# Hybrid recurrent and softmax attention layer with cross attention and feed-forward

A Trainium2 kernel in Tile, and a series of changes to it. Each change is traced through the code, then its result is given.

The kernel runs one layer over 1024 tokens: two kinds of attention heads, an output projection, cross attention to 256 memory positions, and a squared-ReLU feed-forward part. Every fp32 operand of the large matmuls is split into a high and a low F32R part, and `mm3` adds three TensorE products of these in a PSUM bank. The first feed-forward product uses seven block products per weight pair in place of eight, with the block sums of the weights formed by `left_up` and the job order given by `jobs`. ScalarE, VectorE and GpSimd do the splits, activations and sums, while DMAs move weights and intermediates between DRAM and tagged SBUF slots. Semaphores come from the tracked reads and writes of each tile, and a tile gets a slot when the tag has one free.

## The inputs

The reference program's inputs, by name, type and shape:

~~~text
x: float32 [1, 1024, 1024]
mem: float32 [1, 256, 1024]
ln1: float32 [1, 1024]
w_in: float32 [1, 1024, 3600]
ml_conv_w: float32 [1, 4, 1024]
ml_conv_b: float32 [1, 1024]
ml_b_i: float32 [1, 4]
ml_b_f: float32 [1, 4]
ml_norm: float32 [1, 512]
fx_b_f: float32 [1, 8]
w_out: float32 [1, 1024, 1024]
ln_x: float32 [1, 1024]
ln_mem: float32 [1, 1024]
w_xq: float32 [1, 1024, 1024]
w_xkv: float32 [1, 1024, 2048]
w_xo: float32 [1, 1024, 1024]
ln2: float32 [1, 1024]
w_ff1: float32 [1, 1024, 4096]
w_ff2: float32 [1, 4096, 1024]
ln_f: float32 [1024]
~~~

## The kernel

This version passes the check below. Parts that the changes do not touch are left out, as marked.

~~~python
from contextlib import ExitStack, contextmanager
import numpy as np
import concourse.bass as bass
import concourse.tile as tile
from concourse import mybir
from concourse._compat import with_exitstack
F32 = mybir.dt.float32
F32R = mybir.dt.float32r
AF = mybir.ActivationFunctionType
ALU = mybir.AluOpType
PSUM = bass.MemoryType.PSUM
DRAM = bass.MemoryType.DRAM
COMPUTE = (mybir.EngineType.PE, mybir.EngineType.Activation, mybir.EngineType.DVE, mybir.EngineType.Pool)
P = 128
T = 1024
TH = 512
D = 1024
KT = D // P
NM = 256
MLH = 4
FXH = 8
FXD = 64
XH = 4
DFF = 4096
KX = 1
CA, CB = {0: (2, 2), 1: (1, 2), 2: (1, 4)}[KX]
EPS = 1e-6
BIG = 1e30
def log1p_poly(degree=11):
    n = 400
    t = np.cos(np.pi * (np.arange(n) + 0.5) / n)
    x = (t + 1) / 2
    c = np.polynomial.chebyshev.Chebyshev.fit(x, np.log1p(x) / x, degree - 1, domain=[0, 1])
    return [float(v) for v in c.convert(kind=np.polynomial.Polynomial).coef[::-1]]
@with_exitstack
def hybrid_layer(ctx: ExitStack, tc: tile.TileContext, a: dict, out: bass.AP):
    nc = tc.nc
    v, s, g = nc.vector, nc.scalar, nc.gpsimd
    pool = ctx.enter_context(tc.tile_pool(name="sb", bufs=1))
    psum = ctx.enter_context(tc.tile_pool(name="ps", bufs=1, space=PSUM))
    dram = ctx.enter_context(tc.tile_pool(name="dr", bufs=1, space=DRAM))
    count = [0]
    def name(tag):
        count[0] += 1
        return f"{tag}_{count[0]}"
    def sb(tag, shape, bufs, dt=F32):
        return pool.tile(shape, dt, tag=tag, name=name(tag), bufs=bufs)
    def act(dt=F32R):
        return sb("act", [P, 8, TH], 7, dt)
    def quarters(dt=F32):
        t = act(dt).rearrange("p (i a) b -> p i (a b)", i=4)
        return [t[:, i] for i in range(4)]
    BUFS = dict(a=1, b=2, c=2, d=2, e=2, f=2, p=2, y=1)
    def w4(shape=(P, 1024), dt=F32):
        t = sb("w4", [P, 1024], 5, dt)[: shape[0]]
        return t.rearrange("p (a b) -> p a b", b=shape[2]) if len(shape) == 3 else t
    def z4():
        return sb("z4", [P, T + 3], 2)
    def w2(tag, n=512, dt=F32, p=P):
        return sb("r_" + tag, [P, 512], BUFS[tag], dt)[:p, :n]
    def col(tag, n=1, bufs=3):
        return sb("c_" + tag, [P, 8], bufs)[:, :n]
    PBUFS = dict(sc=3, mm=1, m2=1, tp=2, ov=1)
    def ps_tile(tag):
        return psum.tile([P, 512], F32, tag=tag, name=name(tag), bufs=PBUFS[tag])
    def sc():
        return ps_tile("sc")
    def tp():
        return ps_tile("tp")
    def ov_():
        return ps_tile("ov")
    turn = [0]
    banks = ["mm", "tp", "m2", "tp"]
    def mm():
        tag = banks[turn[0] % len(banks)]
        turn[0] += 1
        return ps_tile(tag)
    def const(n, shape, dt=F32):
        return pool.tile(shape, dt, tag=n, name=n, bufs=1)
# ... lines 80 to 93 left out
    vec = const("vec", [P, a["vec"].shape[1]])
    def split(hi, lo, src, scale=None):
        if scale is None:
            s.activation(hi, src, AF.Copy)
            return v.tensor_tensor(out=lo, in0=src, in1=hi.bitcast(F32), op=ALU.subtract)
        else:
            s.activation(hi, src, AF.Copy, scale=scale)
            return v.scalar_tensor_tensor(out=lo, in0=src, scalar=scale, in1=hi.bitcast(F32), op0=ALU.mult, op1=ALU.subtract)
# ... lines 102 to 104 left out
    def in_order():
# ... lines 106 to 109 left out
        for i in traced[start:]:
            if i.engine not in COMPUTE:
                continue
            if i.engine in last_of:
                tc.add_manual_dep(
# ... lines 115 to 119 left out
            last_of[i.engine] = i.name
    def rotate(*tags):
        spare[tags] = spare.get(tags, -1) + 1
        return w2(tags[spare[tags] % len(tags)])
    def weights(src, n=1024):
        return weight_parts(weight_load(src, n))
    def weight_load(src, n=1024):
        raw = sb("wr", [P, 1024], 2)[:, :n]
        load(raw, src)
        return raw
    def weight_parts(raw):
        n = raw.shape[1]
        hi = sb("wh", [P, 1024], 3, F32R)[:, :n]
        lo = sb("wl", [P, 1024], 3, F32R)[:, :n]
        split(hi, lo, raw)
        return hi, lo
    def mm3(ps, w, x, first, last, more=False):
        nc.tensor.matmul(ps, w[1], x[0], start=first, stop=False, skip_group_check=more)
        nc.tensor.matmul(ps, w[0], x[1], start=False, stop=False, skip_group_check=more)
        nc.tensor.matmul(ps, w[0], x[0], start=False, stop=last, skip_group_check=more)
    def both(pair, f):
        return f(pair[0]), f(pair[1])
# ... lines 142 to 155 left out
    def spread(ps, cols, n):
        for t in range(n):
            nc.tensor.matmul(ps[:, t * P : (t + 1) * P], cols[:, t : t + 1].broadcast_to([P, P]), ident, start=True, stop=True)
    def sum_cols(ps, src, n):
        for t in range(n):
            nc.tensor.matmul(ps[:, t : t + 1], src[:, t * P : (t + 1) * P], ones, start=True, stop=True)
    def square_sum(acc, x, first, by=s, add=v):
        sq = acc if first else w2("c")[:, : x.shape[-1]]
        if by is s:
            s.activation(sq, x, AF.Square)
        else:
            by.tensor_tensor(out=sq, in0=x, in1=x, op=ALU.mult)
        if not first:
            add.tensor_tensor(out=acc, in0=sq, in1=acc, op=ALU.add)
    def rsqrt_sums(acc, r, nt, parts=1, bank=None, over=None):
        ps = (bank or ov_)()
        for t in range(nt):
            for e in range(parts):
                at = (e * nt + t) * P
                nc.tensor.matmul(ps[:, t : t + 1], acc[:, at : at + P], ones, start=e == 0, stop=e == parts - 1)
        rsqrt_cols(r, ps[:, :nt], 1.0 / D, nt, over)
    def rsqrt_row(acc, r, nt, parts=1, bank=None, over=None):
        rsqrt_sums(acc, r, nt, parts, bank, over)
        rb = (bank or ov_)()
        spread(rb, r, nt)
        return rb[:, : nt * P]
    rowd = dram.tile([4, T], F32, name="rowd")
    def to_row(dst, cols, n, at, bank=None):
        ps = (bank or ov_)()
        nc.tensor.transpose(ps[:n, :P], cols, ident)
        s.activation(dst[:n, :P], ps[:n, :P], AF.Copy)
        load(at.rearrange("o (t q) -> (o t) q", t=n), dst[:n, :P])
        w = min(dst.shape[1], n * P)
        return load(dst, at[:, :w].broadcast_to([P, w]))
    row = const("row", [P, T])
    rcol = const("rcol", [P, 8])
    def proj(w, x, tiles, kn=KT, order=None, into=None):
        wv = both(w, lambda t: t.rearrange("p (k c) -> p k c", k=kn))
        for half, n in order or [(hf, n) for n in range(tiles) for hf in range(2)]:
            ps = mm() if into is None else into
            for k in range(kn):
                mm3(ps, both(wv, lambda t: t[:, k, n * P : (n + 1) * P]), both(x[half], lambda t: t[:, k]), k == 0, k == kn - 1)
            yield n, half, ps
    VEC = {}
# ... lines 200 to 204 left out
    kxd = dram.tile([XH, P, 2, 2, NM], F32, name="kxd")
    vxd = dram.tile([XH, P, 2, 2, NM], F32, name="vxd")
    hmd = dram.tile([P, 2, KT, NM], F32, name="hmd")
# ... lines 208 to 229 left out
    def mv_of(hd, t):
        return mv[hd // 2][:, t, hd % 2 * 256 : hd % 2 * 256 + 256]
    def mv_sink(t, c, ps):
        o = mv[c][:, t].rearrange("p (h e c) -> p h e c", h=2, e=2)
        split(o[:, :, 0], o[:, :, 1], ps.rearrange("p (h c) -> p h c", h=2), rcol[:, t : t + 1])
    def load_x(hf, i):
        for k in range(4 * i, 4 * i + 4):
            load(xs[hf][k], a["x"][:, k, hf * TH : hf * TH + TH])
    def load_x(hf, k):
        load(xs[hf][k], a["x"][:, k, hf * TH : hf * TH + TH])
# ... lines 240 to 250 left out
    GC = 16
    WV = 256 + GC
# ... lines 253 to 255 left out
    def cut_x(hf, k):
        split(h[hf][0][:, k], h[hf][1][:, k], xs[hf][k], vec[:, VEC["ln1"] + k :][:, 0:1])
    def first_values(hf, k, ts):
        w = both(ws[k // 3], lambda z: z[:, k % 3])
        for t in ts:
            mm3(tiles[hf][t], both(h[hf], lambda z: z[:, k, t * P : (t + 1) * P]), w, k == 0, k == KT - 1)
    def cut_w(k):
        w = both(ws[k // 3], lambda z: z[:, k % 3, :256])
        split(*w, raws[k // 4][:, k % 4 * 256 : k % 4 * 256 + 256])
    def cut_gates(i):
        w = both(ws[i], lambda z: z[:, :, 256:])
        split(*w, wg_raw[:, 3 * i : min(3 * i + 3, KT)])
    wide = [w4() for _ in range(3)]
    pairs_ = lambda hf, k: (xa, xb)[hf][:, k - 1 : k + 1].rearrange("p a b -> p (a b)")
    def square_to(t, hf, k):
        s.activation(t, pairs_(hf, k), AF.Square)
    def add_to(t, u):
        return v.tensor_tensor(out=t, in0=t, in1=u, op=ALU.add)
    small = w4()
    GW = 12
    z, e, q, lf = (small[:, i:j].rearrange("p (t c) -> p t c", c=c) for i, j, c in ((0, 128, GC), (128, 224, GW), (224, 320, GW), (320, 416, GW)))
    def first_sink(hf, t):
        ps = tiles[hf][t]
        mv_sink(4 * hf + t, 0, ps[:, :256])
        v.tensor_scalar(out=z[:, 4 * hf + t], in0=ps[:, 256:], scalar1=rcol[:, 4 * hf + t : 4 * hf + t + 1], scalar2=None, op0=ALU.mult)
# ... lines 281 to 322 left out
    def row_first():
        to_row(row, rcol, 8, rowd[0:1])
# ... lines 325 to 340 left out
    rows = dram.tile([MLH, T], F32, name="rows")
    gcol = const("gcol", [P, 8, MLH])
    emc = const("emc", [P, 8, MLH])
    decay = dram.tile([2, 2, GW, T], F32, name="decay")
# ... lines 345 to 376 left out
    def token_major(w_src, sink, cs=(0, 1), between={}):
        for c in cs:
            ws = [both(weights(w_src[c, i]), lambda t: t.rearrange("p (k c) -> p k c", k=4)) for i in range(2)]
            for t in range(8):
# ... lines 381 to 387 left out
                sink(t, c, ps)
    def conv_silu(n, hi, lo):
        w = weights(a["w_in"][n])
        z = z4()
# ... lines 392 to 447 left out
    mix = dram.tile([2, 2, P, KT, TH], F32, name="mix")
    facd = dram.tile([MLH, T], F32, name="facd")
# ... lines 450 to 515 left out
    fqk = dram.tile([2, 2, 4, P, T], F32, name="fqk")
# ... lines 517 to 525 left out
    fvd = dram.tile([FXH, P, 8, 2 * FXD], F32, name="fvd")
    def fv_sink(t, c, ps):
        o = rotate("b", "p", "c").bitcast(F32R).rearrange("p (h e c) -> p h e c", h=4, e=2)
        split(o[:, :, 0], o[:, :, 1], ps.rearrange("p (h c) -> p h c", h=4), rcol[:, t : t + 1])
        load(fvd[4 * c : 4 * c + 4, :, t].rearrange("h p c -> p h c"), o.bitcast(F32).rearrange("p h e c -> p h (e c)"))
    closing = iter(())
    def ml_project(hd):
        qk = quarters(F32R) if hd % 2 else [w4(dt=F32R) for _ in range(4)]
        q, k = qk[:2], qk[2:]
        yk = conv_silu(MLH + hd, *k)
# ... lines 536 to 542 left out
        sums = carry(hd, q, yq, *state)
        og = w4()
        for _, hf, ps in proj(weights(a["w_in"][8 + hd]), h, 1):
            o = og[:, hf * TH : hf * TH + TH]
            v.tensor_tensor(out=o, in0=ps, in1=row[:, hf * TH : hf * TH + TH], op=ALU.mult)
            s.activation(o, o, AF.Tanh, scale=0.5)
        return q, k, og, *sums
# ... lines 550 to 563 left out
    for _ in range(2):
# ... lines 565 to 567 left out
        g.memset(t[0:2, 3].bitcast(F32), 1.0)
        stacks.append(t)
    coming = []
    def fx_load(hd):
        n, e = divmod(hd, 2)
        hs = stacks[hd % 2]
        rng = slice(e * FXD, e * FXD + FXD)
        lo_, up = slice(0, FXD), slice(FXD, P)
        for rows_, i, which, part in ((lo_, 0, 0, 0), (up, 0, 0, 1), (lo_, 1, 1, 0), (up, 1, 1, 0), (up, 2, 0, 0), (up, 3, 1, 1)):
            coming.append((hs[rows_, i], fqk[which, part, n, rng, :]))
        for at_, i, sign in ((0, 2, 0), (32, 3, 1)):
            coming.append((hs[at_ : at_ + 2, i], decay[sign, :, MLH + hd, :]))
    def fx_step():
        if coming:
            dst, src = coming.pop(0)
            load(dst.bitcast(F32), src)
    class Tile:
        def __init__(self, hd, i, pt):
            self.hd, self.i, self.pt = hd, i, pt
            self.wid = (i + 1) * P
            self.parts = [(c0, min(c0 + TH, self.wid)) for c0 in range(0, self.wid, TH)]
            self.mxs, self.dens = col("mx", 2), col("den", 2)
            self.ps = []
        def score(self, e):
# ... lines 592 to 598 left out
            if c1 == self.wid:
                nc.tensor.matmul(sp[:, c1 - c0 - P : c1 - c0], identb, causal, start=False, stop=True)
            self.ps.append(sp[:, : c1 - c0])
        def top(self, e):
            v.tensor_reduce(out=self.mxs[:, e : e + 1], in_=self.ps[e], axis=mybir.AxisListType.X, op=ALU.max, negate=True)
            if e:
                v.tensor_tensor(out=self.mxs[:, 1:2], in0=self.mxs[:, 0:1], in1=self.mxs[:, 1:2], op=ALU.min)
        def exp(self, e):
            s.activation(self.pt[:, slice(*self.parts[e])], self.ps[e], AF.Exp, bias=self.mxs[:, e : e + 1], accum_out=self.dens[:, e : e + 1])
            if e:
                s.activation(self.mxs[:, 0:1], self.mxs[:, 0:1], AF.Exp, bias=self.mxs[:, 1:2], scale=-1.0)
        def scale(self):
            den = self.dens[:, 0:1]
            if len(self.parts) > 1:
                v.scalar_tensor_tensor(out=den, in0=den, scalar=self.mxs[:, 0:1], in1=self.dens[:, 1:2], op0=ALU.mult, op1=ALU.add)
            v.reciprocal(den, den)
            for e, c in enumerate(self.parts):
                x = self.pt[:, slice(*c)]
                g.tensor_scalar(out=x, in0=x, scalar1=den, scalar2=self.mxs[:, 0:1] if e + 1 < len(self.parts) else 1.0, op0=ALU.mult, op1=ALU.mult)
    cut_turn = [0]
    class Values:
        def __init__(self, hd, hf, j, pts, fv, ov):
            self.hd, self.hf, self.j, self.pts, self.fv, self.ov = hd, hf, j, pts, fv, ov
            self.d0 = max(0, j - 4 * hf)
            self.last = j == 4 * hf + 3
        def turn(self):
            self.ps = tp()
            for d in range(self.d0, 4):
                nc.tensor.transpose(self.ps[:, d * P : (d + 1) * P], self.pts[d][:, self.j * P : (self.j + 1) * P], ident)
        def cut(self):
# ... lines 629 to 632 left out
            else:
                t = w4(dt=F32R)
                self.p = t[:, :TH], t[:, TH:]
            ph, pl = self.p
            if self.d0 == 3:
                for t in self.p:
                    g.memset(t[:, 256:384].bitcast(F32), 0.0)
            split(ph[:, c], pl[:, c], self.ps[:, c])
        def add(self):
            c0 = min(self.d0 * P, 256)
            for t in self.p[::-1]:
                nc.tensor.matmul(self.ov[:, c0:], self.fv[:, self.j], t[:, c0:], start=self.j == 0 and t is self.p[1], stop=self.last and t is self.p[0])
    om = {}
    def fx_close(hd, hf, ov):
        if hd % 2 == 0:
            om[hf] = w2("f")
        rng = slice(hd % 2 * FXD, hd % 2 * FXD + FXD)
        t = w2("c")
        s.activation(t[0:FXD], ov[FXD:], AF.Copy)
        v.tensor_tensor(out=om[hf][rng], in0=ov[0:FXD], in1=t[0:FXD], op=ALU.add)
    def fx_store(hd, hf):
        hi, lo = w2("y", dt=F32R), om[hf].bitcast(F32R)
        split(hi, lo, om[hf])
        load(mix[hf, 0, :, MLH + hd // 2], hi.bitcast(F32))
        load(mix[hf, 1, :, MLH + hd // 2], lo.bitcast(F32))
    rooms = {}
    def score_parts():
        for hd in range(FXH):
            for hf in range(2):
# ... lines 662 to 664 left out
                else:
                    t = [w4((P, 2, TH)) for _ in range(2)]
                    rooms[hd, hf] = [t[d // 2][:, d % 2, : (1 + d) * P] for d in range(4)]
                for d in range(4):
# ... lines 669 to 673 left out
    def fv_load(hd):
        t = w4((P, 8, P), F32R)
        load(t.bitcast(F32), fvd[hd])
        return t
    def value_steps():
        fvs = {0: fv_load(0)}
        for hd in range(FXH):
            for hf in range(2):
# ... lines 682 to 684 left out
                del rooms[hd, hf]
                if hf == 0 and hd + 1 < FXH:
                    fvs[hd + 1] = fv_load(hd + 1)
            del fvs[hd]
    x1d = dram.tile([2, P, KT, TH], F32, name="x1d")
    def mix_load(k0, k1, hf):
        t = act().rearrange("p (e k) c -> p e k c", e=2)
        for p_ in range(2):
            load(t[:, p_, : k1 - k0].bitcast(F32), mix[hf, p_, :, k0:k1])
        return [(t[:, 0, k], t[:, 1, k]) for k in range(k1 - k0)]
    def mix_tile(k, hf):
        t = z4()[:, :T].bitcast(F32R).rearrange("p (e c) -> p e c", e=2)
        for p_ in range(2):
            load(t[:, p_].bitcast(F32), mix[hf, p_, :, k])
        return t[:, 0], t[:, 1]
# ... lines 700 to 711 left out
    def key_unit(n):
        def run(ws):
            w = both(ws[0], lambda t: t.rearrange("p (k c) -> p k c", k=KT))
            ps = mm()
            for k in range(KT):
                mm3(ps[:, :NM], both(w, lambda t: t[:, k]), (hm[:, 0, k], hm[:, 1, k]), k == 0, k == KT - 1)
                yield 1.5, k == KT - 1, lambda: sink(ps)
        def sink(ps):
            t = rotate("p", "a").rearrange("p (e c) -> p e c", e=2)
            v.tensor_tensor(out=t[:, 1], in0=ps[:, :NM], in1=row_m, op=ALU.mult)
            def store():
                split(t[:, 0].bitcast(F32R), t[:, 1].bitcast(F32R), t[:, 1])
                load(kxd[n // 2, :, :, n % 2], t)
            return store
        return [a["w_xk"][n]], run
    def value_unit(hd):
        def run(ws):
            ws = [both(w, lambda t: t.rearrange("p (k c) -> p k c", k=4)) for w in ws]
            for t in range(2):
                ps = mm()[:, :NM]
                for k in range(KT):
                    x = (hm[:, 0, k, t * P : (t + 1) * P], hm[:, 1, k, t * P : (t + 1) * P])
                    mm3(ps, x, both(ws[k // 4], lambda z: z[:, k % 4]), k == 0, k == KT - 1)
                    yield 1.5, k == KT - 1, lambda: sink(t, ps)
        def sink(t, ps):
            o = rotate("p", "a").bitcast(F32R).rearrange("p (e c) -> p e c", e=2)
            split(o[:, 0], o[:, 1], ps, rcol_m[:, t : t + 1])
            load(vxd[hd, :, :, t], o.bitcast(F32))
        return [a["w_xv"][hd, i] for i in range(2)], run
    mixes = {}
    def out_unit(hf, n):
        def run(ws):
            if n == 0 and hf == 0 or n == 4 and hf == 0:
                mixes[n // 4] = mix_load(0, MLH, n // 4) + [mix_tile(k, n // 4) for k in range(MLH, MLH + KX)]
            x = rotate("p", "a")
            load(x, a["x"][:, n, hf * TH : hf * TH + TH])
            w = both(ws[0], lambda t: t.rearrange("p (k c) -> p k c", k=MLH + KX))
# ... lines 749 to 752 left out
        def sink(x, ps):
            v.tensor_tensor(out=x, in0=ps, in1=x, op=ALU.add)
            load(x1d[hf, :, n], x)
# ... lines 756 to 762 left out
    def raw_load():
        n = len(raws_)
        if n < len(sources):
            src = sources[n][1]
            raw = sb("wr", [P, 1024], 2)[:, : src.shape[-1]]
            last_raw[:] = [load(raw, src)]
            raws_.append(raw)
    def cut_half():
        n, e = divmod(halves[0], 2)
        raw = raws_[n]
        c = raw.shape[-1]
        if e == 0:
            cuts_.setdefault(sources[n][0], []).append(tuple(sb(t, [P, 1024], 3, F32R)[:, :c] for t in ("wh", "wl")))
        hi, lo = cuts_[sources[n][0]][-1]
        c = slice(e * c // 2, (e + 1) * c // 2)
        s.activation(hi[:, c], raw[:, c], AF.Copy)
        (v if e else g).tensor_tensor(out=lo[:, c], in0=raw[:, c], in1=hi[:, c].bitcast(F32), op=ALU.subtract)
        halves[0] += 1
        if e:
            raw_load()
    def cut_for(u, most=99):
        while most and halves[0] < 2 * len(sources) and sources[halves[0] // 2][0] <= u:
            cut_half()
            most -= 1
    now = [0]
    def filler():
        for u, (srcs, run) in enumerate(units):
            now[0] = u
            cut_for(u)
            yield from run(cuts_.pop(u))
    parts, steps_, fill = score_parts(), value_steps(), filler()
    scored, exped, adds, ended = [], [], [], []
    spent = [0.0]
    LAG, LEAD_ = 2, 13
    stores, topped = [], []
    def slot(values, until):
        with in_order():
            todo_ = late[:]
            late.clear()
            closing = bool(ended)
            while ended:
                fx_close(*ended[0])
                hd, hf, _ = ended.pop(0)
                if hd % 2:
                    stores.append((hd, hf, True))
            x = next(steps_, None) if values else None
            if x:
                x.turn()
            while adds and not closing and len(adds) >= (LAG if x else 1):
                y = adds.pop(0)
                y.add()
                if y.last:
                    ended.append((y.hd, y.hf, y.ov))
                    break
            tops = scored[:]
# ... lines 818 to 820 left out
            if x:
                x.cut()
                adds.append(x)
            exps = topped[:]
            topped[:] = tops
            for t, e in exps:
                t.exp(e)
            while exped:
                exped.pop(0).scale()
            exped.extend(t for t, e in exps if e == len(t.parts) - 1)
            fx_step()
            part = next(parts, None)
            if part:
                part[0].score(part[1])
                scored.append(part)
            late.extend(filter(None, [f() for f in todo_]))
            if stores and stores[0][2]:
                stores[0] = (*stores[0][:2], False)
            elif stores:
                fx_store(*stores.pop(0)[:2])
            while spent[0] < until:
                step = next(fill, None)
                if step is None:
                    break
                spent[0] += step[0]
                if step[1]:
                    late.append(step[2])
                    break
            n, e = divmod(halves[0], 2)
            if until and n < len(sources) and (e or sum(u >= now[0] for u, _ in sources[:n]) < 3):
                cut_half()
        return x
    fx_load(0)
    fx_load(1)
    while coming:
        fx_step()
    for i in range(LEAD_):
# ... lines 858 to 866 left out
    RATE, DELAY = 3.6, 3
    n = 0
    while slot(True, max(n - DELAY, 0) * RATE):
        n += 1
        if n == 2:
            cut_for(0)
    while adds or late or ended or stores:
        n += 1
        slot(False, (n - DELAY) * RATE)
    for step in fill:
        n, e = divmod(halves[0], 2)
        if n < len(sources) and (e or sum(u >= now[0] for u, _ in sources[:n]) < 3):
            cut_half()
        if step[1]:
# ... lines 881 to 885 left out
    for hf in range(2):
        hi, lo = act(), act()
        acc = w2("b")
        def full_sink(n, hf, ps):
            t = rotate("p", "d", "e")
            with tc.issue_after(last_raw[0].ins):
                load(t, x1d[hf, :, n])
            v.tensor_tensor(out=t, in0=ps, in1=t, op=ALU.add)
            done = load(x1d[hf, :, n], t)
            if hf == 0 and n == 1:
                with tc.issue_after(done.ins):
                    mix_fx.append(mix_load(MLH + KX, KT, 1))
            split(hi[:, n], lo[:, n], t, vec[:, VEC["ln_x"] + n :][:, 0:1])
            square_sum(acc, t, n == 0, add=g)
            if hf == 1 and n == KT - 3:
                mix_done.append(done)
            if hf and n == 2:
                row_second(0, acc0)
        def row_second(hf, acc):
            c = rcol[:, 4 * hf : 4 * hf + 4]
            rsqrt_sums(acc, c, 4)
            at = slice(hf * TH, hf * TH + TH)
            to_row(row[:, at], c, 4, rowd[2:3, at])
        out_proj(a["w_out_b"], mix_fx[hf], hf, full_sink)
        h2.append((hi, lo))
        acc0 = acc
    def cross_head(hd, hf, oh, ol):
        q = []
        for kk in range(2):
            t = [rotate(*tags).bitcast(F32R) for tags in ((("b",), ("c",)), (("p",), ("a", "y")))[kk]]
            for _, _, ps in proj(weights(a["w_xq"][2 * hd + kk]), h2, 1, order=[(hf, 0)], into=ps_tile(("mm", "m2")[kk])):
                split(*t, ps, 1.0 / 16.0)
            q.append(t)
        kx, vx = w4(dt=F32R), w4(dt=F32R)
        with tc.issue_after(mix_done[0].ins):
            load(kx.bitcast(F32), kxd[hd].rearrange("p e k c -> p (e k c)"))
# ... lines 922 to 939 left out
            g.tensor_scalar(out=pr[:, i], in0=pr[:, i], scalar1=rden[:, i : i + 1], scalar2=1.0, op0=ALU.mult, op1=ALU.mult)
        yield
        for m in range(2):
            ps = tp()
            for i in range(4):
                nc.tensor.transpose(ps[:, i * P : (i + 1) * P], pr[:, i, m * P : (m + 1) * P], ident)
            split(*pts[m], ps)
        for kk in range(2):
            n = 2 * hd + kk
            ov = ov_()
            for m in range(2):
                mm3(ov, both(vx_parts, lambda z: z[:, m, kk * P : (kk + 1) * P]), pts[m], m == 0, m == 1)
            split(oh[:, n], ol[:, n], ov)
    x2d = dram.tile([P, KT // 2, 2, 2, TH], F32, name="x2d")
    ys, free = [[], []], []
    def y_next(hf):
        if not free:
            n = len(ys[0]) + len(ys[1])
            if n < 10:
                x = w4()
                free.extend((x[:, :TH], x[:, TH:]))
            else:
                free.append(w2("def"[(n - 10) % 3]))
        ys[hf].append(free.pop(0))
    NB = 8
    ORDER = ("11", "t1", "t3", "t2", "21", "t4", "22")
    right = [dram.tile([7, P, 2, 2, TH], F32, name=f"right{b}") for b in range(NB - 1)]
    plain = dram.tile([4, P, 2, 2, TH], F32, name="plain")
    cycle = ("sc", "mm", "tp", "sc", "m2", "tp", "sc", "ov")
    def bank():
        turn[0] += 1
        return ps_tile(cycle[turn[0] % 8])
    def sub(out_, x, y, by=v):
        by.tensor_tensor(out=out_, in0=x, in1=y, op=ALU.subtract)
    def h_tile():
        t = act()
        return t[:, 0:4], t[:, 4:8]
    H = {}
    def raw_pair(p_, n0, n1):
        raws = [sb("wr", [P, 1024], 2) if p_ % 2 else z4()[:, :1024] for _ in range(2)]
        for raw, n in zip(raws, (n0, n1)):
            load(raw, a["w_ff1"][n])
        return raws
    todo = [(b, k, 4 * b + k, 4 * b + 2 + k) for b in range(NB) for k in range(2)]
    cuts = {}
    def left_up(p_, group):
        if group == 0:
            raws[p_] = raw_pair(p_, *todo[p_][2:])
        r1, r2 = raws[p_]
        x11, x12, x21, x22 = r1[:, :TH], r1[:, TH:], r2[:, :TH], r2[:, TH:]
        hi, lo = (sb(t, [P, 1024], 3, F32R) for t in ("wh", "wl"))
        split(hi, lo, (r1, r2, r1)[group])
        if group == 0:
            h22, l22 = (w2(t, dt=F32R) for t in ("bc" if p_ else "ay"))
            split(h22, l22, x22)
            cuts[p_, 4] = both((h22, l22), lambda t: t.rearrange("p (k c) -> p k c", k=4))
            by = g if p_ > 1 else v
            sub(x11, x11, x21, by)
            by.tensor_tensor(out=x21, in0=x21, in1=x22, op=ALU.add)
            sub(x22, x22, x11, by)
            sub(x12, x12, x22, by)
        for e in range(2):
            cuts[p_, ((1, 2), (5, 6), (7, 3))[group][e]] = both((hi, lo), lambda t: t[:, e * TH : e * TH + TH].rearrange("p (k c) -> p k c", k=4))
        if group == 2:
            del raws[p_]
    raws = {}
    RIGHTS = {1: "11", 2: "21", 5: "t1", 6: "t2", 3: "22", 7: "t3", 4: "t4"}
    NP = len(todo)
    both_of = lambda p_: [(q_, i) for i in RIGHTS for q_ in (p_, p_ + 1)]
    jobs = both_of(0)
    for p_ in range(2, NP - 2):
        jobs += [(p_, 1)] + ([(p_ - 1, 4)] if p_ > 2 else []) + [(p_, i) for i in (5, 2, 6, 3, 7)]
    jobs += [(NP - 2, 1), (NP - 3, 4)] + both_of(NP - 2)[1:]
    GROUP = {1: 0, 2: 0, 5: 1, 6: 1, 7: 2, 3: 2}
    first = {}
    for at, (p_, i) in enumerate(jobs):
        if i in GROUP:
            first.setdefault((p_, GROUP[i]), at)
    prep = sorted(first, key=first.get)
    LEAD = 5
    def prepare(at):
        while prep and first[prep[0]] <= at + LEAD:
            left_up(*prep.pop(0))
    def cut_h(c, hf, ks=range(4)):
        k0 = 4 if c in ("21", "22", "t4") else 0
        for k in ks:
            ins = split(H[c][0][:, k], H[c][1][:, k], ys[hf][k0 + k])
        return ins
    accs = [w2("b") for _ in range(2)]
    inv = gcol.rearrange("p a b -> p (a b)")[:, :8]
    def xo_sink(n, hf, ps):
        t = rotate("p", "y", "a") if hf == 0 else w2("p")
        load(t, x1d[hf, :, n])
        v.tensor_tensor(out=t, in0=ps, in1=t, op=ALU.add)
        load(x2d[:, n // 2, n % 2, hf], t)
        square_sum(accs[hf], t, n == 0)
        y_next(hf)
        v.scalar_tensor_tensor(out=ys[hf][n], in0=t, scalar=vec[:, VEC["ln2"] + n : VEC["ln2"] + n + 1], in1=row[:, hf * TH : hf * TH + TH], op0=ALU.mult, op1=ALU.mult)
    def norm_factors(hf):
        ps = bank()
        sum_cols(ps[:, 0:4], accs[hf], 4)
        c = slice(4 * hf, 4 * hf + 4)
        v.tensor_scalar(out=inv[:, c], in0=ps[:, 0:4], scalar1=1.0 / D, scalar2=EPS, op0=ALU.mult, op1=ALU.add)
        for _ in range(2):
            v.tensor_tensor(out=inv[:, c], in0=inv[:, c], in1=rcol[:, c], op=ALU.mult)
    def first_half(n):
        for _, _, ps in proj(weights(a["w_xo"][n]), os_, 1, order=[(0, 0)]):
            xo_sink(n, 0, ps)
        c = "21" if n > 3 else "11"
        if n % 4 == 0:
            H[c] = h_tile()
        cut_h(c, 0, (n % 4,))
    os_ = []
    for hf in range(2):
        oh, ol = act(), act()
        for hd in range(XH):
            steps = cross_head(hd, hf, oh, ol)
            next(steps)
            if hf and hd == XH - 1:
                for n in range(2):
                    first_half(n)
            for _ in steps:
                pass
            if hd == hf == 0:
                row_second(1, acc0)
        os_.append((oh, ol))
    for n in range(2, KT):
        first_half(n)
    H.update({c: h_tile() for c in ("t1", "t2")})
    for n in range(KT):
        w = weights(a["w_xo"][n])
        if n == 1:
            norm_factors(0)
        if n in (1, 7):
            left_up(*prep.pop(0))
        for _, _, ps in proj(w, os_, 1, order=[(1, 0)]):
            xo_sink(n, 1, ps)
        k = n % 4
        sub(ys[0][k], ys[1][n], ys[0][k])
        cut_h("t2" if n > 3 else "t1", 0, (k,))
    H.update({c: h_tile() for c in ("22", "t3", "t4")})
    parts = [[ys[hf][4 * i + k] for k in range(4)] for i in range(2) for hf in range(2)]
    def third(k):
        y12, y22 = parts[1][k], parts[3][k]
        sub(y12, y22, y12)
        cut_h("t3", 1, (k,))
    def fourth(k):
        y11, y21 = parts[0][k], parts[2][k]
        sub(y21, y21, y11)
        cut_h("t4", 0, (k,))
    rest = [lambda k=k: cut_h("22", 1, (k,)) for k in range(4)] + [lambda k=k: third(k) for k in range(4)] + [lambda k=k: fourth(k) for k in range(4)]
    def squared(x, y):
        s.activation(x, y, AF.Relu)
        s.activation(x, x, AF.Square)
    class Pair:
        def __init__(self, p_):
            self.p_ = p_
            self.u = {}
        def add(self, out_, ps, x):
            v.tensor_tensor(out=out_, in0=ps, in1=x, op=ALU.add)
        def run(self, i, l):
            r = H[RIGHTS[i]]
            at_ = {1: "a", 2: "a", 5: "c", 3: "c", 6: "b", 7: "b", 4: "b"}[i]
            if i in (1, 5, 6):
                setattr(self, at_, bank())
            ps = getattr(self, at_)
            for k in range(4):
                mm3(ps, both(l, lambda t: t[:, k]), both(r, lambda t: t[:, k]), i in (1, 5, 6) and k == 0, k == 3, True)
            u = self.u
            if i == 1:
                self.p1 = w2("p") if 1 < self.p_ < NP - 2 else row[:, TH * (self.p_ % 2) :][:, :TH]
                s.activation(self.p1, ps, AF.Copy)
            elif i == 2:
                u["11"] = rotate("a", "y") if self.p_ > 1 else w2("p")
                squared(u["11"], ps)
            elif i == 5:
                t = w4()
                u["22"], self.t1 = t[:, :TH], t[:, TH:]
                self.add(u["22"], ps, self.p1)
# ... lines 1119 to 1129 left out
                u["21"] = self.p1
                self.add(u["21"], ps, u["21"])
                squared(u["21"], u["21"])
    def put(dst, x):
        hi = rotate("d", "e").bitcast(F32R)
        split(hi, x.bitcast(F32R), x)
        load(dst[0], hi.bitcast(F32))
        load(dst[1], x)
    def put_right(b, k, pair):
        u11, u12, u21, u22 = (pair.u[c] for c in ("11", "12", "21", "22"))
        t1 = pair.t1
        to = lambda c: [right[b][ORDER.index(c), :, p_, k] for p_ in range(2)]
        t = {}
        def one():
            sub(t1, u12, u11)
            put(to("11"), u11)
        def two():
            x = w4()
            t[2], t[4] = x[:, :TH], x[:, TH:]
            sub(t[2], u22, t1)
            sub(u12, u22, u12, g)
            put(to("t1"), t1)
        def four():
            sub(t[4], t[2], u21)
            put(to("22"), u22)
        return [one, two, lambda: put(to("t3"), u12), four, lambda: put(to("21"), u21), lambda: put(to("t2"), t[2]), lambda: put(to("t4"), t[4])]
    def put_plain(k, pair):
        f = lambda i, hf: lambda: put([plain[2 * i + k, :, p_, hf] for p_ in range(2)], pair.u[f"{i + 1}{hf + 1}"])
        return [f(i, hf) for hf in range(2) for i in range(2)]
    after = [None]
    def left(src):
        q = sb("wr", [P, 1024], 2)
        after[0] = load(q, src)
        q = q.rearrange("p (q c) -> p q c", q=4)
        q21, q11, q12, q22 = (q[:, i] for i in range(4))
        sums = z4()[:, :1024].rearrange("p (q c) -> p q c", q=4)
        s1, s2, s3, s4 = (sums[:, i] for i in range(4))
        for o, x, y, op in ((s1, q21, q22, ALU.add), (s2, s1, q11, ALU.subtract), (s3, q11, q21, ALU.subtract), (s4, s2, q12, ALU.subtract)):
            g.tensor_tensor(out=o, in0=x, in1=y, op=op)
        hq, lq = (w4(dt=F32R)[:, :768].rearrange("p (q c) -> p q c", q=3) for _ in range(2))
        split(hq, lq, q[:, 1:])
        hs, ls = (sb(t, [P, 1024], 3, F32R).rearrange("p (q c) -> p q c", q=4) for t in ("wh", "wl"))
        split(hs, ls, sums)
        f = lambda hi, lo, i: both((hi, lo), lambda t: t[:, i].rearrange("p (k c) -> p k c", k=2))
        return {1: f(hq, lq, 0), 2: f(hq, lq, 1), 3: f(hs, ls, 3), 4: f(hq, lq, 2), 5: f(hs, ls, 0), 6: f(hs, ls, 1), 7: f(hs, ls, 2)}
    stretches = [(n, hf) for n in range(KT) for hf in range(2)]
    held = []
    def stretch(n, hf):
        x = x2d[:, n // 2, n % 2, hf]
        if not held:
            held.append(rotate("d", "e"))
            load(held[0], x)
        else:
            t = held.pop()
            v.tensor_tensor(out=t, in0=t, in1=row[:, hf * TH : hf * TH + TH], op=ALU.mult)
            load(x, t)
    pairs = {}
    later = []
    for at, (p_, i) in enumerate(jobs):
        prepare(at)
        for _ in range(2 if at < 2 else 1):
            if rest and at:
                rest.pop(0)()
        if at == 6:
            norm_factors(1)
        if at == 30:
            to_row(row, inv, 8, rowd[3:4], bank)
        if at > 30 and at % 2 == 0 and stretches:
            stretch(*stretches[0])
            if at % 4 == 2:
                stretches.pop(0)
        if at == len(jobs) - 3:
            lefts = left(a["w_ff2q"][0, 0])
        if later:
            later.pop(0)()
        pair = pairs.setdefault(p_, Pair(p_))
        pair.run(i, cuts.pop((p_, i)))
        if i == 4:
            b, k = todo[p_][:2]
            later += put_right(b, k, pair) if b < NB - 1 else put_plain(k, pair)
            del pairs[p_]
    for f in later:
        f()
    SEVEN = (1, 5, 7, 6, 2, 4, 3)
    def rights(b, at):
        t = act()
        n = min(2, 7 - at)
        for e in range(n):
            load(t[:, 4 * e : 4 * e + 4].bitcast(F32), right[b][at + e].rearrange("p e k c -> p (e k) c"))
        return {SEVEN[at + e]: (t[:, 4 * e : 4 * e + 2], t[:, 4 * e + 2 : 4 * e + 4]) for e in range(n)}
    x2 = []
    def x2_load(m):
        if m % 2 == 0:
            x2.append(act(F32).rearrange("p (m i h) c -> p m i h c", m=2, i=2))
        load(x2[m // 2][:, m % 2], x2d[:, m])
    steps = [(b, m) for b in range(NB - 1) for m in range(4)]
    r = {}
    r.update(rights(0, 0))
    r.update(rights(0, 2))
    x2_load(0)
    r.update(rights(0, 4))
    r.update(rights(0, 6))
    def distances(op, m):
        x = x2[m // 2][:, m % 2]
        for i, hf in ((0, 1), (1, 0)):
            g.tensor_tensor(out=x[:, i, hf], in0=x[:, i, hf], in1=x[:, 1, 1], op=op)
    for at, (b, m) in enumerate(steps):
        now = lefts
        if m == 0:
            r_now, r = r, {}
        if at + 1 < len(steps):
            b1, m1 = steps[at + 1]
            lefts = left(a["w_ff2q"][b1, m1])
        with tc.issue_after(after[0].ins):
            if at < 3:
# ... lines 1245 to 1250 left out
        x = x2[m // 2][:, m % 2]
        x11, x12, x21, x22 = (x[:, i, j] for i in range(2) for j in range(2))
        held = {}
        for i, of, y, op in ((1, 1, x22, ALU.add), (5, 5, x22, ALU.add), (7, 7, x22, ALU.add), (6, 6, x22, ALU.add), (2, 1, x11, ALU.add), (4, 5, x21, ALU.subtract), (3, 7, x12, ALU.subtract)):
            if of == i:
                held[of] = bank()
            ps = held[of]
            for k in range(2):
                mm3(ps, both(now[i], lambda t: t[:, k]), both(r_now[i], lambda t: t[:, k]), of == i and k == 0, k == 1, True)
            v.tensor_tensor(out=y, in0=y, in1=ps, op=op)
        if b == NB - 2:
            distances(ALU.add, m)
    us = []
    for i in range(2):
        t = act()
        for e in range(2):
            load(t[:, 4 * e : 4 * e + 4].bitcast(F32), plain[2 * i + e].rearrange("p e h c -> p (e h) c"))
            us.append(both((0, 2), lambda z: t[:, 4 * e + z : 4 * e + z + 2].rearrange("p h c -> p (h c)")))
    w = {}
    def last_weights(i):
        raw = weight_load(a["w_ff2"][i])
        if i < 3:
            w[i] = weight_parts(raw)
        else:
            w[i] = w4(dt=F32R), w4(dt=F32R)
            split(*w[i], raw)
        w[i] = both(w[i], lambda t: t.rearrange("p (k c) -> p k c", k=4))
    def finish(acc, hf, c0, wid, parts, last):
        rb = rsqrt_row(acc, col("r", wid // P), wid // P, parts, bank, inv[:, 4 * hf + c0 // P :][:, : wid // P])
        if not last:
            at_ = row[:, hf * TH + c0 : hf * TH + c0 + wid]
            s.activation(at_, rb, AF.Copy)
            rb = at_
# ... lines 1284 to 1290 left out
    for hf, c0, c1 in ((0, 0, TH), (1, 0, 256), (1, 256, TH)):
# ... lines 1292 to 1294 left out
        for n in range(KT):
# ... lines 1296 to 1301 left out
            v.tensor_tensor(out=y, in0=ps, in1=y, op=ALU.add)
            if n == KT - 1 and parts == 2:
                s.activation(acc[:, wid:], y, AF.Square)
            else:
                square_sum(acc[:, :wid], y, n == 0)
            s.activation(y, y, AF.Copy, scale=vec[:, VEC["ln_f"] + n :][:, 0:1])
            if n:
                next(ending, None)
        ending = finish(acc, hf, c0, wid, parts, c1 == TH and hf)
    for _ in ending:
        pass
# ... lines 1313 to 1348 left out
def kernel(**inputs):
# ... lines 1350 to 1353 left out
    aps = {n: nc.dram_tensor(n, x.shape, mybir.dt.from_np(x.dtype), kind="ExternalInput").ap() for n, x in arrays.items()}
    out = nc.dram_tensor("out", [P, KT, T], F32, kind="ExternalOutput").ap()
# ... lines 1356 to 1361 left out
~~~

## The check

Each version is built for the chip and then run in the instruction-level simulator with its race detector on. The run must end, and the outputs must be finite and agree with the reference within bounds. A version can fail by a data race (a PSUM bank conflict among them), a semaphore race, a deadlock, NaN or inf, wrong values, a read of memory that it has not written, or a refusal by the build. The simulator fills memory that was never written with NaN and refuses most reads of bytes that still belong to an earlier tile. Tile gives a tile its slot at its first write; tiles of one tag take their slots in the order in which the code first writes them, while other ready work may be reordered; a deadlock over slots is found when the kernel is built.

## Change 1, to the kernel above

~~~diff
--- before.py
+++ after.py
@@ -982,22 +982,24 @@
         return raws
     todo = [(b, k, 4 * b + k, 4 * b + 2 + k) for b in range(NB) for k in range(2)]
     cuts = {}
+    def sums_up(p_):
+        r1, r2 = raw_pair(p_, *todo[p_][2:])
+        t = sb("wl", [P, 1024], 3, F32R).bitcast(F32)
+        raws[p_] = r1, r2, t
+        x11, x12, x21, x22 = r1[:, :TH], r1[:, TH:], r2[:, :TH], r2[:, TH:]
+        h22, l22 = (w2(t, dt=F32R) for t in ("bc" if p_ else "ay"))
+        split(h22, l22, x22)
+        cuts[p_, 4] = both((h22, l22), lambda t: t.rearrange("p (k c) -> p k c", k=4))
+        s3, s4 = t[:, :TH], t[:, TH:]
+        by = g if p_ > 1 else v
+        sub(s3, x11, x21, by)
+        by.tensor_tensor(out=x21, in0=x21, in1=x22, op=ALU.add)
+        sub(x22, x22, s3, by)
+        sub(s4, x12, x22, by)
     def left_up(p_, group):
-        if group == 0:
-            raws[p_] = raw_pair(p_, *todo[p_][2:])
-        r1, r2 = raws[p_]
-        x11, x12, x21, x22 = r1[:, :TH], r1[:, TH:], r2[:, :TH], r2[:, TH:]
-        hi, lo = (sb(t, [P, 1024], 3, F32R) for t in ("wh", "wl"))
-        split(hi, lo, (r1, r2, r1)[group])
-        if group == 0:
-            h22, l22 = (w2(t, dt=F32R) for t in ("bc" if p_ else "ay"))
-            split(h22, l22, x22)
-            cuts[p_, 4] = both((h22, l22), lambda t: t.rearrange("p (k c) -> p k c", k=4))
-            by = g if p_ > 1 else v
-            sub(x11, x11, x21, by)
-            by.tensor_tensor(out=x21, in0=x21, in1=x22, op=ALU.add)
-            sub(x22, x22, x11, by)
-            sub(x12, x12, x22, by)
+        x = raws[p_][(0, 1, 2)[group]]
+        hi, lo = sb("wh", [P, 1024], 3, F32R), x.bitcast(F32R)
+        split(hi, lo, x)
         for e in range(2):
             cuts[p_, ((1, 2), (5, 6), (7, 3))[group][e]] = both((hi, lo), lambda t: t[:, e * TH : e * TH + TH].rearrange("p (k c) -> p k c", k=4))
         if group == 2:
@@ -1016,10 +1018,13 @@
         if i in GROUP:
             first.setdefault((p_, GROUP[i]), at)
     prep = sorted(first, key=first.get)
+    firsts = sorted((at, p_) for (p_, group), at in first.items() if group == 0)
     LEAD = 5
     def prepare(at):
         while prep and first[prep[0]] <= at + LEAD:
             left_up(*prep.pop(0))
+        while firsts and firsts[0][0] <= at + 9:
+            sums_up(firsts.pop(0)[1])
     def cut_h(c, hf, ks=range(4)):
         k0 = 4 if c in ("21", "22", "t4") else 0
         for k in ks:
@@ -1070,6 +1075,8 @@
         w = weights(a["w_xo"][n])
         if n == 1:
             norm_factors(0)
+        if n in (1, 5):
+            sums_up(firsts.pop(0)[1])
         if n in (1, 7):
             left_up(*prep.pop(0))
         for _, _, ps in proj(w, os_, 1, order=[(1, 0)]):
@@ -1172,16 +1179,16 @@
         split(hs, ls, sums)
         f = lambda hi, lo, i: both((hi, lo), lambda t: t[:, i].rearrange("p (k c) -> p k c", k=2))
         return {1: f(hq, lq, 0), 2: f(hq, lq, 1), 3: f(hs, ls, 3), 4: f(hq, lq, 2), 5: f(hs, ls, 0), 6: f(hs, ls, 1), 7: f(hs, ls, 2)}
-    stretches = [(n, hf) for n in range(KT) for hf in range(2)]
+    stretches = list(range(KT))
     held = []
-    def stretch(n, hf):
-        x = x2d[:, n // 2, n % 2, hf]
+    def stretch(n):
+        x = x2d[:, n // 2, n % 2].rearrange("p h c -> p (h c)")
         if not held:
-            held.append(rotate("d", "e"))
+            held.append(w4())
             load(held[0], x)
         else:
             t = held.pop()
-            v.tensor_tensor(out=t, in0=t, in1=row[:, hf * TH : hf * TH + TH], op=ALU.mult)
+            v.tensor_tensor(out=t, in0=t, in1=row, op=ALU.mult)
             load(x, t)
     pairs = {}
     later = []
@@ -1194,9 +1201,9 @@
             norm_factors(1)
         if at == 30:
             to_row(row, inv, 8, rowd[3:4], bank)
-        if at > 30 and at % 2 == 0 and stretches:
-            stretch(*stretches[0])
-            if at % 4 == 2:
+        if at > 30 and at % 4 == 0 and stretches:
+            stretch(stretches[0])
+            if at % 8 == 4:
                 stretches.pop(0)
         if at == len(jobs) - 3:
             lefts = left(a["w_ff2q"][0, 0])
~~~

The change moves the weight-quadrant sums from left_up into an earlier sums_up, stores two sums in a wl tile, writes low parts in place, and makes stretch handle full-width w4 rows. Two things are to be checked: whether the wr tiles sums_up fills at n == 5 leave every later weights call a slot, and whether each wl tile sums_up takes is released before the tag's later tiles need it.

Tag `wr` has two slots. At `n == 5` the call is `sums_up(1)`; pair 1 is odd, so `raw_pair` takes both with `sb("wr", [P, 1024], 2)`. `left_up` now uses `x.bitcast(F32R)` as the low part. So r1 stays live through `left_up(1, 0)` and the `mm3` calls on `cuts[1, 1]` and `cuts[1, 2]`, and r2 through `left_up(1, 1)` and products 5 and 6.

At n = 6, `weights(a["w_xo"][n])` needs another `wr` tile in `weight_load`, with 2 of 2 held. `left_up(1, 0)` is called at n = 7, so its `wh` tile follows those of `weight_parts` for n = 6 and n = 7; that of `left_up(1, 1)` is later still. The load waits for r1 or r2, these wait for their splits, the splits wait behind n = 6's `wh` tile, and that tile is cut from the load. The circle is closed.

Tag `wl` has three slots. The tiles of `sums_up(0)` and `sums_up(1)` hold two, and the third can serve n = 6 and n = 7 in turn. The build stops over `wr`.

Verdict: it deadlocks.

Result: the version deadlocked.

~~~text
DeadlockException: Deadlock detected!
Tile z4_1727_9311 (needed by I-9313, InstDMACopy from kernel.py::981) is waiting for a slot of tag 'z4' of pool 'sb' (bufs=2); all of that tag's slots are held by z4_1657_8886, z4_1658_8887.
Tile wr_1699_9123 (needed by I-9124, InstDMACopy from kernel.py::128) is waiting for a slot of tag 'wr' of pool 'sb' (bufs=2); all of that tag's slots are held by wr_1690_9073, wr_1691_9074.
Tile act_1715_9213 (needed by I-9294, InstActivation from kernel.py::97) is waiting for a slot of tag 'act' of pool 'sb' (bufs=7); all of that tag's slots are held by act_1478_7883, act_1479_7884, act_1594_8503, act_1625_8702, act_1645_8829, act_1646_8830, act_1714_9212.
If the tiles on a line above must be live at the same time, raise bufs= for their tag or give some of them another tag.
[cut]
~~~

## Change 2, to the kernel above

This one passes the check and is taken as given; a later change starts from it.

~~~diff
--- before.py
+++ after.py
@@ -994,10 +994,11 @@
             split(h22, l22, x22)
             cuts[p_, 4] = both((h22, l22), lambda t: t.rearrange("p (k c) -> p k c", k=4))
             by = g if p_ > 1 else v
-            sub(x11, x11, x21, by)
             by.tensor_tensor(out=x21, in0=x21, in1=x22, op=ALU.add)
-            sub(x22, x22, x11, by)
+            sub(x22, x21, x11, by)
             sub(x12, x12, x22, by)
+            sub(x11, h22.bitcast(F32), x22, by)
+            by.tensor_tensor(out=x11, in0=x11, in1=l22.bitcast(F32), op=ALU.add)
         for e in range(2):
             cuts[p_, ((1, 2), (5, 6), (7, 3))[group][e]] = both((hi, lo), lambda t: t[:, e * TH : e * TH + TH].rearrange("p (k c) -> p k c", k=4))
         if group == 2:
@@ -1172,16 +1173,16 @@
         split(hs, ls, sums)
         f = lambda hi, lo, i: both((hi, lo), lambda t: t[:, i].rearrange("p (k c) -> p k c", k=2))
         return {1: f(hq, lq, 0), 2: f(hq, lq, 1), 3: f(hs, ls, 3), 4: f(hq, lq, 2), 5: f(hs, ls, 0), 6: f(hs, ls, 1), 7: f(hs, ls, 2)}
-    stretches = [(n, hf) for n in range(KT) for hf in range(2)]
+    stretches = list(range(KT))
     held = []
-    def stretch(n, hf):
-        x = x2d[:, n // 2, n % 2, hf]
+    def stretch(n):
+        x = x2d[:, n // 2, n % 2].rearrange("p h c -> p (h c)")
         if not held:
-            held.append(rotate("d", "e"))
+            held.append(w4())
             load(held[0], x)
         else:
             t = held.pop()
-            v.tensor_tensor(out=t, in0=t, in1=row[:, hf * TH : hf * TH + TH], op=ALU.mult)
+            v.tensor_tensor(out=t, in0=t, in1=row, op=ALU.mult)
             load(x, t)
     pairs = {}
     later = []
@@ -1194,9 +1195,9 @@
             norm_factors(1)
         if at == 30:
             to_row(row, inv, 8, rowd[3:4], bank)
-        if at > 30 and at % 2 == 0 and stretches:
-            stretch(*stretches[0])
-            if at % 4 == 2:
+        if at > 30 and at % 4 == 0 and stretches:
+            stretch(stretches[0])
+            if at % 8 == 4:
                 stretches.pop(0)
         if at == len(jobs) - 3:
             lefts = left(a["w_ff2q"][0, 0])
~~~

## Change 3, on top of change 2

~~~diff
--- before.py
+++ after.py
@@ -994,11 +994,10 @@
             split(h22, l22, x22)
             cuts[p_, 4] = both((h22, l22), lambda t: t.rearrange("p (k c) -> p k c", k=4))
             by = g if p_ > 1 else v
+            sub(x11, x11, x21, by)
             by.tensor_tensor(out=x21, in0=x21, in1=x22, op=ALU.add)
-            sub(x22, x21, x11, by)
+            sub(x22, x22, x11, by)
             sub(x12, x12, x22, by)
-            sub(x11, h22.bitcast(F32), x22, by)
-            by.tensor_tensor(out=x11, in0=x11, in1=l22.bitcast(F32), op=ALU.add)
         for e in range(2):
             cuts[p_, ((1, 2), (5, 6), (7, 3))[group][e]] = both((hi, lo), lambda t: t[:, e * TH : e * TH + TH].rearrange("p (k c) -> p k c", k=4))
         if group == 2:
~~~

The change returns the sums in left_up to forming x11 minus x21 first and subtracting that from x22, with h22 and l22 no longer read there. Two things are to be checked: whether each of x11, x21, x22 and x12 is read at its intended value before it is overwritten, and whether the split of x22 into h22 and l22 reads x22 before the sums replace it.

For group 0, `split(hi, lo, (r1, r2, r1)[group])` first reads the original x11 and x12. `sub(x11, x11, x21, by)` then reads original x11 and x21, and the add into x21 reads x21 and x22, neither yet overwritten. `sub(x22, x22, x11, by)` gives x22 - (x11 - x21), and `sub(x12, x12, x22, by)` reads that new x22. In the version it starts from, x22 was (x21 + x22) - x11 and x11 ended as x11 - x21, so r1 and r2 hold the same four values up to rounding. The Trainium skill's page "VectorE: DVE Perf Modes" says that on VectorE the DRAIN does not make a same-engine read after a write safe and that a semaphore does; these pairs are tracked tile accesses, so the waits are emitted.

`split(h22, l22, x22)` stands above the sums. Its `s.activation` and its subtraction on `v` both read x22, and the first line to overwrite x22 is `sub(x22, x22, x11, by)`, which tracking holds behind both reads. `cuts[p_, 4]` therefore keeps the original x22. Two fewer reads of h22 and l22 leave product 4 as their last reader.

Verdict: it passes the check.

Result: the version passed the check.

## Change 4, to the kernel above

~~~diff
--- before.py
+++ after.py
@@ -994,10 +994,11 @@
             split(h22, l22, x22)
             cuts[p_, 4] = both((h22, l22), lambda t: t.rearrange("p (k c) -> p k c", k=4))
             by = g if p_ > 1 else v
-            sub(x11, x11, x21, by)
             by.tensor_tensor(out=x21, in0=x21, in1=x22, op=ALU.add)
-            sub(x22, x22, x11, by)
+            sub(x22, x21, x11, by)
             sub(x12, x12, x22, by)
+            sub(x11, h22.bitcast(F32), x22, by)
+            by.tensor_tensor(out=x11, in0=x11, in1=l22.bitcast(F32), op=ALU.add)
         for e in range(2):
             cuts[p_, ((1, 2), (5, 6), (7, 3))[group][e]] = both((hi, lo), lambda t: t[:, e * TH : e * TH + TH].rearrange("p (k c) -> p k c", k=4))
         if group == 2:
~~~

The change reorders the in-place sums in left_up so that x22 comes from the new x21 minus x11, and x11 is rebuilt last from h22, x22 and l22. Two things are to be checked: whether h22 plus l22 minus the new x22 reproduces x11 minus x21 within the bounds, and whether x11 and x12 are read by group 0's split before the sums overwrite them.

The add makes x21 into x21 + x22. `sub(x22, x21, x11, by)` then reads that sum and the still original x11, so x22 becomes x21 + x22 - x11, equal up to rounding to the old x22 - (x11 - x21). The last two lines form h22 - (x21 + x22 - x11) + l22. `split(h22, l22, x22)`, whose reads of x22 tracking keeps ahead of the write to x22, made h22 a rounded copy of x22 and l22 the remainder, so this is x11 - x21 up to rounding. The pair already stands for x22 in `cuts[p_, 4]`; x11 takes on the error of that pair and four fp32 roundings where there was one. Nothing is divided or scaled up, so the outputs move only at rounding level.

`split(hi, lo, (r1, r2, r1)[group])` stands above the sums in `left_up` and, for group 0, reads r1 on ScalarE and again on VectorE. x12 is first overwritten by `sub(x12, x12, x22, by)`, and x11 by `sub(x11, h22.bitcast(F32), x22, by)`. Both writes touch bytes of r1 that the split reads, so the tracked write-after-read dependencies hold them behind it. Products 1 and 2 keep the original blocks, and group 2 later reads the finished sums.

Verdict: it passes the check.

Result: the version passed the check.
